# A change to a kernel

A Trainium2 kernel in raw Bass. Each change is traced through the code before it is run; then its result is given, and at the end why.

## The inputs

From the reference program:

~~~python
D_MODEL = 1024
BATCH = 1
SEQ = 512
DEPTH = 1
DEC_BATCH = 1
DEC_SEQ = 64
PAST_LEN = 256
CHUNK = 64
QBLOCK = 128
HEAD_DIM = 64
A_HEADS = 8
A_KV_HEADS = 2
IDX_HEADS = 8
IDX_DIM = 64
B_HEADS = 4
TOPK_MAX = 256
D_FF = -(-8 * D_MODEL // (3 * 256)) * 256
ROPE_THETA = 10000.0
EPS = 1e-6
A_WIDTH = A_HEADS * HEAD_DIM
A_KV_WIDTH = A_KV_HEADS * HEAD_DIM
IDX_Q_WIDTH = IDX_HEADS * IDX_DIM
B_QK_WIDTH = B_HEADS * 2 * HEAD_DIM
B_V_WIDTH = B_HEADS * 2 * HEAD_DIM
IN_SPLITS = (A_WIDTH, A_KV_WIDTH, A_KV_WIDTH, IDX_Q_WIDTH, IDX_DIM, IDX_HEADS,
             B_QK_WIDTH, B_QK_WIDTH, B_V_WIDTH, D_MODEL, D_MODEL)
IN_COLS = sum(IN_SPLITS)
SPLIT_POINTS = tuple(sum(IN_SPLITS[:i + 1]) for i in range(len(IN_SPLITS) - 1))
IDX_SCALE = (IDX_HEADS * IDX_DIM) ** -0.5
ATTN_SCALE = HEAD_DIM ** -0.5
kernel_name = 'hybrid_dsa_diff_stream_encoder_step'
_drawn_inputs = setup_inputs
def setup_inputs(seed: int = 0) -> dict:
    key = jax.random.key(seed)
    ks = jax.random.split(key, 32)
    D = D_MODEL
    def nrm(k, shape, scale):
        return jax.random.normal(k, shape, jnp.float32) * scale
    return {
        'x_prompt': nrm(ks[0], (BATCH, SEQ, D), 1.0),
        'x_sample': nrm(ks[1], (DEC_BATCH, DEC_SEQ, D), 1.0),
        'cache_a_k': nrm(ks[2], (DEPTH, DEC_BATCH, PAST_LEN, A_KV_HEADS, HEAD_DIM), 1.0),
        'cache_a_v': nrm(ks[3], (DEPTH, DEC_BATCH, PAST_LEN, A_KV_HEADS, HEAD_DIM), 1.0),
        'cache_idx_k': nrm(ks[4], (DEPTH, DEC_BATCH, PAST_LEN, IDX_DIM), 1.0),
        'cache_b_k': nrm(ks[5], (DEPTH, DEC_BATCH, PAST_LEN, B_HEADS, 2, HEAD_DIM), 1.0),
        'cache_b_v': nrm(ks[6], (DEPTH, DEC_BATCH, PAST_LEN, B_HEADS, 2 * HEAD_DIM), 1.0),
        'c_prompt': nrm(ks[7], (BATCH, D), 1.0),
        'c_sample': nrm(ks[8], (DEC_BATCH, D), 1.0),
        'w_ada': nrm(ks[9], (DEPTH, D, 6 * D), 0.5 * D ** -0.5),
        'b_ada': nrm(ks[10], (DEPTH, 6 * D), 0.02),
        'g_pre_mix': 1.0 + nrm(ks[11], (DEPTH, D), 0.05),
        'g_post_mix': 1.0 + nrm(ks[12], (DEPTH, D), 0.05),
        'g_pre_ffn': 1.0 + nrm(ks[13], (DEPTH, D), 0.05),
        'g_post_ffn': 1.0 + nrm(ks[14], (DEPTH, D), 0.05),
        'w_in': nrm(ks[15], (DEPTH, D, IN_COLS), D ** -0.5),
        'lam_q1': nrm(ks[16], (DEPTH, HEAD_DIM), 0.1),
        'lam_k1': nrm(ks[17], (DEPTH, HEAD_DIM), 0.1),
        'lam_q2': nrm(ks[18], (DEPTH, HEAD_DIM), 0.1),
        'lam_k2': nrm(ks[19], (DEPTH, HEAD_DIM), 0.1),
        'w_o_a': nrm(ks[20], (DEPTH, A_WIDTH, D), A_WIDTH ** -0.5),
        'w_o_b': nrm(ks[21], (DEPTH, B_V_WIDTH, D), B_V_WIDTH ** -0.5),
        'w_out': nrm(ks[22], (DEPTH, D, D), D ** -0.5),
        'w_gate': nrm(ks[23], (DEPTH, D, D_FF), D ** -0.5),
        'w_up': nrm(ks[24], (DEPTH, D, D_FF), D ** -0.5),
        'w_down': nrm(ks[25], (DEPTH, D_FF, D), D_FF ** -0.5),
    }
def setup_inputs(seed=0):
    import zlib
    import numpy as np
    out = dict(_drawn_inputs(seed))
    spreads = {}
    factors = {'g_post_mix': 3.707, 'g_pre_ffn': 2.902, 'g_post_ffn': 3.882}
    for name, (base, spread) in spreads.items():
        noise = np.random.default_rng([zlib.crc32(name.encode()), seed]).standard_normal(out[name].shape)
        drawn = base * np.exp(spread * noise) if base else spread * noise
        out[name] = __import__('jax').numpy.asarray(drawn.astype(out[name].dtype))
    for name, factor in factors.items():
        out[name] = (out[name] * factor).astype(out[name].dtype)
    return out
~~~

## The kernel

This version passes the check below. Parts that the changes do not touch are left out, as marked.

~~~python
import math
from contextlib import ExitStack
import numpy as np
import concourse.bass as bass
from concourse import mybir
F32 = mybir.dt.float32
F32R = mybir.dt.float32r
ALU = mybir.AluOpType
ACT = mybir.ActivationFunctionType
AX = mybir.AxisListType
P = 128
D = 1024
KC = D // P
NS, NP_ = 64, 512
T = NS + NP_
HALF = T // 2
# ... lines 17 to 32 left out
TAKEN = -3e38
FAR = 1e30
BLK_DOWN = FC // 2
KH = KC // 2
# ... lines 37 to 42 stand in the diff
NMOV = [max(n, 256) for n in NKEY]
NBLK = [-(-n // P) for n in NKEY]
VBLK = [0, 3, 3, 3, 3]
QUSE = [NS, P, P, P, P]
# ... lines 47 to 79 left out
AT = {c: i for i, c in enumerate(CH)}
ROPES = [c for c in CH if c[0] in ("ki", "qi", "kb", "qb", "ka", "qa")]
ROPE_AT = {c: i for i, c in enumerate(ROPES)}
KTILES = [c for c in ROPES if c[0][0] == "k"]
KT_AT = {c: i for i, c in enumerate(KTILES)}
# ... lines 85 to 90 left out
def schedule():
# ... lines 92 to 116 left out
    def spread(chunks, u, periods):
        stream = [(AT[c], k) for c in chunks for k in range(KC)]
        for i, (c, k) in enumerate(stream):
# ... lines 120 to 134 left out
    for _ in rounds:
# ... lines 136 to 186 left out
def build(nc, a, o):
    with ExitStack() as ctx:
        base = -(-nc.sbuf_base // 64) * 64
        at = {"x": base}
        def own_hi_at(a0):
            return -(-(a0 + 2 * KC * T * 4) // 64) * 64
        def sb(name, shape, dt=F32, where=None):
            n = int(np.prod(shape[1:])) * 4
            off = where
            if where is None:
                off = at["x"]
                at["x"] += -(-n // 32) * 32
            assert off + n <= nc.sbuf_usable_end, name
            return nc.alloc_sbuf_tensor_at(name, shape, dt, offset=off), off + n
        cos, _ = sb("cos", [P, T])
        sin, _ = sb("sin", [P, T])
        off_cos, off_sin = base, base + T * 4
        off_cs = at["x"]
        cf, _ = sb("cf", [P, KC, 32])
        row, _ = sb("row", [P, QW])
# ... lines 207 to 212 stand in the diff
        gg, _ = sb("gg", [P, 2, KC, 2])
        ct, _ = sb("ct", [P, KC, 2])
        hmask, _ = sb("hmask", [P, 2])
        wis, _ = sb("wis", [P, 5, IH])
        lam, _ = sb("lam", [P, 3])
        eps, _ = sb("eps", [P, 1])
        nmx, _ = sb("nmx", [P, NU, 2])
        esum, _ = sb("esum", [P, NU, 2])
        rsum, _ = sb("rsum", [P, NU, 2])
        nlr, _ = sb("nlr", [P, 20])
        osq, _ = sb("osq", [P, 20])
        orms, _ = sb("orms", [P, 20])
        top8, _ = sb("top8", [P, 8])
        scratch, _ = sb("scratch", [P, 1])
        shift_g, _ = sb("shift_g", [P, 2])
        shift_u, _ = sb("shift_u", [P, 2])
        raw_off = at["x"]
        raw, _ = sb("raw", [P, RAW, 1024])
        off_whi = at["x"]
        whi, _ = sb("whi", [P, RING, 1024], F32R)
        off_wlo = at["x"]
        wlo, _ = sb("wlo", [P, RING, 1024], F32R)
        h_off = at["x"]
        hh, e1 = sb("hh", [P, KC, T], F32R)
        hl, _ = sb("hl", [P, KC, T], F32R)
        at["x"] += 4 * KC * 2 * 4
        off_l2 = h_off + 2 * KC * HX * 4
        xres = [sb(f"xres{h}", [P, KC, HALF], where=off_l2 + h * KC * HX * 4)[0] for h in range(2)]
        A0 = at["x"]
# ... lines 242 to 245 left out
        oT, _ = sb("oT", [P, KC, T], F32, A0)
# ... lines 247 to 288 left out
        for off in (off_k1, off_z):
            n = off
            for i in range(RAW_A // 2):
                r_, n = sb(f"rawa{len(rawa)}", [P, 1024], F32, n)
                rawa.append(r_)
# ... lines 294 to 303 left out
        x1, _ = sb("x1", [P, KC, T], F32, A0)
# ... lines 305 to 316 left out
        rstd2, _ = sb("rstd2", [P, T], F32, A1)
# ... lines 318 to 321 left out
        acc1, _ = sb("acc1", [P, T], F32, off_cos)
        acc2, _ = sb("acc2", [P, T], F32, off_cs + 64)
        ft, _ = sb("ft", [P, T], F32, off_cos)
        sg, _ = sb("sg", [P, T], F32, off_sin)
        rms3, _ = sb("rms3", [P, T], F32, off_cos)
        rstd3, _ = sb("rstd3", [P, T], F32, off_sin)
# ... lines 328 to 331 left out
        SLOT, TB, FT = 512 * 4, KH * HX * 4, T * 4
# ... lines 333 to 346 left out
        off_k3 = off_ymo + 3 * TB
        assert off_k3 + 2 * SLOT <= off_hf1
        off_op = [(off_k0, off_k0_lo), (off_kk1, off_kk1 + SLOT), (off_kk1 + 2 * SLOT, off_kk1 + 3 * SLOT), (off_k3, off_k3 + SLOT)]
# ... lines 350 to 357 left out
        gt, _ = sb("gt", [P, T], F32, off_cos)
        up, n = sb("up", [P, 2, HX], F32, off_sin)
        assert n <= off_cs + 64
        off_f = [off_own_lo + FT * i for i in range(2)]
        off_f += [off_whi + TB + FT * i for i in range(3)] + [off_wlo + TB + FT * i for i in range(3)]
        off_f += [off_hf1 + FT * i for i in range(8)] + [off_r1 + FT * i for i in range(2)]
        off_f += [off_b[1] + FT * i for i in range(2)] + [off_b[3] + FT * i for i in range(2)]
        assert len(off_f) == FC and off_r1 + 2 * FT <= A1 and off_f[1] + FT <= nc.sbuf_usable_end
# ... lines 366 to 370 left out
        fh = [sb(f"fh{t}", [P, T], F32R, places[t // 2][0] + t % 2 * FT)[0] for t in range(FC)]
# ... lines 372 to 378 left out
        dhi1, n = sb("dhi1", [P, BLK_DOWN * P], F32R, off_s)
        dlo1, n = sb("dlo1", [P, BLK_DOWN * P], F32R, n)
        assert n <= off_t2 + TB
        dhi, dlo = [dhi0, dhi1], [dlo0, dlo1]
# ... lines 383 to 388 stand in the diff
        pj4 = pb("pj", [P, 4, 512])
        pj = [pj4[:, 0:2, :], pj4[:, 2:4, :]]
        lg = pb("lg", [P, 2, 512])
        tb = pb("tb", [P, 512])
        pvb = pb("pvb", [P, 512])
        def sem(name):
            return ctx.enter_context(nc.semaphore(name))
# ... lines 396 to 421 left out
        ada_sb, ada_cols, ada_done = sem("ada_sb"), sem("ada_cols"), sem("ada_done")
        sq_ready, rstd_ready, x1_ready = sem("sq_ready"), sem("rstd_ready"), sem("x1_ready")
# ... lines 424 to 432 left out
                                                sem("o_ready"))
        on_rms, on_ready, osq_ready = sem("on_rms"), sem("on_ready"), sem("osq_ready")
        ot_hi, ot_lo = sem("ot_hi"), sem("ot_lo")
        m_ready, m_hi, m_lo = sem("m_ready"), sem("m_hi"), sem("m_lo")
# ... lines 437 to 442 stand in the diff
        f_ready, f_hi, f_lo = sem("f_ready"), sem("f_hi"), sem("f_lo")
        y7_full, stat_full, rms_ready, shift_ready = sem("y7_full"), sem("stat_full"), sem("rms_ready"), sem("shift_ready")
        sraw_in = [sem(f"sraw_in{i}") for i in range(4)]
        s_ready, st_hi, st_lo, st_full = sem("s_ready"), sem("st_hi"), sem("st_lo"), sem("st_full")
# ... lines 447 to 461 left out
        for s in SCHED:
# ... lines 463 to 466 left out
            elif s[0] == "otr":
                tile("A" if s[2] in OT_ACT else "D", ("otr", s[2]))
        for d in range(KC):
            tile("D", ("ob", d))
            tile("D", ("oa", d))
# ... lines 472 to 474 left out
        takers += ["D"] * N_STD
        T_DN = len(takers)
        takers += ["A"] * KC
        tile_of["stat3"] = len(takers); takers.append("A")
        N_SUM0 = (KC - 1) + (KC - 2)
# ... lines 480 to 485 left out
                who = takers[n - 2]
                pe.wait_ge(pj_act if who == "A" else pj_dve, taken(n - 2, who))
        SPANS = ((1, 0, NS), (0, NS, T))
# ... lines 489 to 494 stand in the diff
            return lg if n == T_DN else pj[n % 2]
        def pj_view(n):
            return bank_of(n)[:, :, 0:HALF]
# ... lines 498 to 565 left out
        def turns_of(eng, c, r):
# ... lines 567 to 569 left out
            eng.tensor_tensor(zc[:, :], z[:, :], cos[:, :], ALU.mult).then_inc(zc_ready, 1)
            eng.tensor_tensor(zs[:, :], zs[:, :], sin[:, :], ALU.mult).then_inc(zs_ready, 1)
# ... lines 572 to 578 left out
            eng.tensor_tensor(ro[:, r % 2, PAST:KEYS], zc[:, :], zs[:, :], ALU.add).then_inc(rope_o, 1)
# ... lines 580 to 723 left out
        def _(act):
            def hi(c):
# ... lines 726 to 728 left out
                act.activation(parts_of(c)[0], raw_of(c), ACT.Copy).then_inc(w_hi, 1)
            def hi_v(k):
                act.wait_ge(rawv_in[k % RAW_V], 16 * (k // RAW_V + 1))
                act.activation(wv_h[:, k, :], rawv[:, k % RAW_V, :], ACT.Copy).then_inc(wv_hi, 1)
# ... lines 733 to 738 left out
            def rows(n):
# ... lines 740 to 742 left out
                act.activation(row[:, :], lg[:, n % 2, 0:QW], ACT.Copy).then_inc(ada_sb, 1)
# ... lines 744 to 748 left out
            def modulate0(kc):
# ... lines 750 to 753 left out
                for w, c0, c1 in SPANS:
                    ins = act.activation(hf0[:, kc % 3, c0:c1], xt[:, kc, c0:c1], ACT.Identity,
                                         bias=ada[:, kc, w:w + 1], scale=gs[:, 0, kc, w:w + 1])
                ins.then_inc(hf_act, 1)
            def modulated_hi(kc):
# ... lines 759 to 762 left out
                act.activation(hh[:, kc, :], hf0[:, kc % 3, :], ACT.Copy).then_inc(h_hi, 1)
# ... lines 764 to 788 left out
            def rope_evac(c):
# ... lines 790 to 797 left out
                act.activation(two(zs[0:64, :]), pj_view(n)[64:128], ACT.Copy).then_inc(pj_act, 1)
            def rope_split(c):
# ... lines 800 to 811 left out
                else:
                    act.activation(q_of(name)[0], ro[:, r % 2, PAST:KEYS], ACT.Copy, scale=q_scale(name)).then_inc(rope_hi, 1)
            def gate_evac(name, d):
# ... lines 815 to 818 left out
                act.activation(two(gz[i % 2][:, :]), pj_view(n), ACT.Copy).then_inc(pj_act, 1)
# ... lines 820 to 829 left out
            def o_hi(i0, i1):
# ... lines 831 to 834 left out
                for kc in OT_ORDER[i0:i1]:
                    if kc == 3:
                        act.wait_ge(pj_dve, taken(tile_of[("otr", 3)], "D"))
                    act.activation(oth[:, kc, :], oT[:, kc, :], ACT.Copy).then_inc(ot_hi, 1)
            ix = 0
            sets = 0
            for s in SCHED:
# ... lines 842 to 849 left out
                elif s[0] == "otr" and s[2] in OT_ACT:
                    tile = tile_of[("otr", s[2])]
                    act.wait_ge(pj_full, full(tile))
                    act.activation(oT[:, s[2], NS:T], pj[tile % 2][:, 0, :], ACT.Copy)
                    act.activation(oT[:, s[2], 0:NS], pj[tile % 2][:, 1, 0:NS], ACT.Copy).then_inc(pj_act, 1)
# ... lines 855 to 860 left out
                elif s[0] == "v":
# ... lines 862 to 864 left out
                    act.activation(two(vt[:, blk, :]), pj[tile_of[("v", t)] % 2][:, :, 0:VH], ACT.Copy)\
# ... lines 866 to 869 left out
                elif s[0] == "idx":
# ... lines 871 to 874 left out
                    act.activation(ee[:, 0, ix % 2, 0:NKEY[t]], lg[:, ix % 2, 0:NKEY[t]], ACT.Relu)\
                       .then_inc(ix_relu, 1)
                    ix += 1
                elif s[0] == "exp":
# ... lines 879 to 885 left out
                    for m in range(2):
                        src = lg[:, m, 0:NKEY[t]] if diff else ee[:, u % 3, m, 0:NKEY[t]]
                        ins = act.activation(ee[:, u % 3, m, 0:NKEY[t]], src, ACT.Exp, bias=nmx[:, u, m:m + 1],
                                             scale=-1.0, accum_out=esum[:, u, m:m + 1])
# ... lines 890 to 892 left out
                elif s[0] == "tr" and not (s[2] and s[1] < 20):
# ... lines 894 to 897 left out
                    act.activation(pt[:, sets % 3, 0:NBLK[t] * P], tb[:, 0:NBLK[t] * P], ACT.Copy)\
# ... lines 899 to 902 left out
                elif s[0] == "bnorm":
                    squares(19)
                    act.wait_ge(osq_ready, 20)
                    act.activation(orms[:, :], osq[:, :], ACT.Sqrt, bias=eps[:, 0:1], scale=1.0 / P)\
# ... lines 907 to 911 left out
            for d in range(KC):
# ... lines 913 to 916 left out
                act.activation(mh[:, d, :], mt[:, :], ACT.Copy).then_inc(m_hi, 1)
                hi(AT[("wo", d)] + RING)
            def y_tile(n, d, sq):
                act.wait_ge(pj_full, full(n))
                act.activation(two(sq[:, d, :]), pj_view(n), ACT.Square).then_inc(ysq_ready, 1)
                gained(ymo[:, d, :], 0, n, d, 0)
                gained(ymo[:, d, :], 0, n, d, 1).then_inc(pj_act, 1)
            def gained(dst, norm, n, d, h):
                for w, c0, c1 in HALF_SPANS[h]:
                    ins = act.activation(dst[:, c0:c1], bank_of(n)[:, h, c0 - h * HALF:c1 - h * HALF], ACT.Copy,
                                         scale=gg[:, norm, d, w:w + 1])
                return ins
            def rms_half(h):
                act.activation(rms1[:, COLS[h]], S_BANK[h], ACT.Sqrt, bias=eps[:, 0:1], scale=1.0 / D).then_inc(rms_ready, 1)
            def square_free(d):
                if d >= 3:
                    act.wait_ge(acc_ready, N_SUM0 + d - 2)
            def f_tile(n, d):
                act.wait_ge(pj_full, full(n))
                square_free(d)
                act.activation(two(sq2[d % 3][:, :]), pj_view(n), ACT.Square).then_inc(ysq_ready, 1)
# ... lines 938 to 940 left out
            def last_tile(n, d, h):
                act.wait_ge(last_full, h + 1)
                square_free(d)
                act.activation(sq2[d % 3][:, h * HALF:(h + 1) * HALF], pj[n % 2][:, h, 0:HALF], ACT.Square)\
# ... lines 945 to 950 stand in the diff
            act.wait_ge(gg_ready, 2)
            for d in range(KC - 2):
                ada_period(KC + d)
# ... lines 954 to 957 left out
            for h in range(2):
                for d in (KC - 2, KC - 1):
# ... lines 960 to 964 left out
                    act.activation(sq1[:, d, COLS[h]], pj[n % 2][:, h, 0:HALF], ACT.Square).then_inc(ysq_ready, 1)
                    ins = gained(ymo[:, d, :], 0, n, d, h)
                    if h:
                        ins.then_inc(pj_act, 1)
# ... lines 969 to 974 stand in the diff
                act.wait_ge(x1_ready, h * KC // 2 + kc // 2 + 1)
                for w, c0, c1 in HALF_SPANS[h]:
                    ins = act.activation(hf1[h][:, kc, c0 - h * HALF:c1 - h * HALF], x1[:, kc, c0:c1], ACT.Copy,
                                         scale=gs[:, 1, kc, w:w + 1])
                ins.then_inc(hf_act, 1)
                act.wait_ge(hf_act, KC // 2 + h * KC + kc + 1)
                act.activation(hh2[h][:, kc, :], hf1[h][:, kc, :], ACT.Copy).then_inc(h_hi, 1)
# ... lines 982 to 989 left out
            for kc in range(KC):
                scaled(1, kc)
                if kc == 4:
                    act.wait_ge(rstd_ready, 2)
# ... lines 994 to 997 left out
            def operand_hi(i, k):
                src = operand(act, i, k)
                operand_free(act, i, k)
                act.activation(op_hi[k][:, :], src, ACT.Copy).then_inc(st_hi, 1)
            def t_split(k):
# ... lines 1003 to 1006 left out
                elif name == "T4":
                    act.wait_ge(pj_full, full(T_GU + 2))
                act.activation(t_h[name][:, :, :], t_f[name], ACT.Copy).then_inc(t_hi, 1)
            for c in (C_GU + 2, C_GU + 3):
                hi(c)
            operand_hi(0, 0)
            act.wait_ge(rstd_ready, 3)
            act.wait_ge(stat_full, 4)
            rms_half(1)
            def std_silu(t):
                act.wait_ge(pj_dve, taken(T_GU + 2 * t, "D"))
                for w, c0, c1 in SPANS:
                    ins = act.activation(sg[:, c0:c1], sg[:, c0:c1], ACT.Silu, bias=shift_g[:, w:w + 1])
# ... lines 1020 to 1032 left out
            def silu(i):
                act.wait_ge(gt_ready, i + 1)
                for w, c0, c1 in SPANS:
                    ins = act.activation(gt[:, c0:c1], gt[:, c0:c1], ACT.Silu, bias=gbuf[:, 2, HALF + w:HALF + w + 1])
                ins.then_inc(sg_ready, 1)
            def copy_p1(i):
# ... lines 1039 to 1041 left out
                act.activation(vbuf[:, 1, :], tb[:, 0:HX], ACT.Copy).then_inc(p1_out, 1)
            def hi_down(d, k):
# ... lines 1044 to 1049 left out
                act.activation(dhi[k][:, :], rawd[:, k, :], ACT.Copy).then_inc(d_hi, 1)
            def f_whole(t0, t1):
                for t in range(t0, t1):
                    act.wait_ge(f_ready, t + 1)
                    act.wait_ge(st_full, made(N_PAIR - 1, FH_AFTER[t]))
                    act.activation(fh[t][:, :], fx[t][:, :], ACT.Copy).then_inc(f_hi, 1)
# ... lines 1056 to 1073 left out
            act.activation(scratch[:, 0:1], eps[:, 0:1], ACT.Sqrt)
# ... lines 1075 to 1082 left out
        def _(pool):
            pool.memset(cf[:, :, :], 0.0).then_inc(consts, 1)
            pool.memset(ones[:, :], 1.0).then_inc(consts, 1)
            pool.memset(eps[:, :], EPS).then_inc(consts, 1)
# ... lines 1087 to 1119 left out
            pool.memset(hf1[0][:, :, HALF:HX], 0.0).then_inc(pads, 1)
            pool.wait_ge(acc_zero, 1)
            def squares(n, d, acc, sq):
                pool.wait_ge(ysq_ready, n * (KC + 2) + d + 1)
                if d:
                    pool.wait_ge(acc_ready, (N_SUM0 if n else KC - 1) + d)
                pool.tensor_tensor(acc[:, :], acc[:, :], sq, ALU.add).then_inc(acc_ready, 1)
# ... lines 1127 to 1135 left out
            for i in range(N_PAIR):
                if i:
                    pool.wait_ge(st_full, made(i - 1, 5))
                for k in POOL_LO:
                    src = operand(pool, i, k)
                    pool.wait_ge(st_hi, whole(i, k))
# ... lines 1142 to 1147 stand in the diff
                pool.wait_ge(down_in[k], 16 * (d + 1))
                pool.wait_ge(d_hi, 2 * d + k + 1)
                wait_down(pool, d - 1, k)
                pool.tensor_tensor(dlo[k][:, :], rawd[:, k, :], dhi[k][:, :].bitcast(F32), ALU.subtract)\
                    .then_inc(d_lo, 1)
            for d in range(KC - 1):
                lo_down(d + 1, 0)
                lo_down(d + 1, 1)
                squares(1, d, acc2, sq2[d % 3][:, :])
        @block.vector
        def _(v):
# ... lines 1159 to 1164 left out
            def ada_columns(n):
                v.wait_ge(ada_cols, n + 1)
                got = tb[:, 0:QW].rearrange("p (b j c) -> p j b c", b=2, j=4)
                runs = [(0, 4)] if n >= 2 else [(0, 2), (2, 4)]
                for j0, j1 in runs:
                    g, m = ADA_SETS[n][j0], 2 * (j1 - j0)
                    ins = v.tensor_tensor(ada[:, g:g + m, :].rearrange("p (j b) c -> p j b c", b=2), got[:, j0:j1, :, 0:2],
                                          bada[:, g:g + m, :].rearrange("p (j b) c -> p j b c", b=2), ALU.add)
                ins.then_inc(ada_done, 1)
            def scale0(half):
                v.wait_ge(ada_done, half + 1)
                k0, k1 = 4 * half, 4 * half + 4
                for w in range(2):
                    v.scalar_tensor_tensor(out=gs[:, 0, k0:k1, w], in0=ada[:, KC + k0:KC + k1, w], scalar=1.0,
                                           in1=gains[:, 0, k0:k1], op0=ALU.add, op1=ALU.mult).then_inc(gs_ready, 1)
            def normalise(kc):
                v.tensor_tensor(xt[:, kc, :], xt[:, kc, :], rstd0[:, :], ALU.mult).then_inc(xn_ready, 1)
            v.wait_ge(sq_ready, 2)
            v.tensor_tensor(acc0[:, :], sq0[:, 0, :], sq0[:, 1, :], ALU.add).then_inc(acc_ready, 1)
            for kc in range(2, KC):
                v.wait_ge(sq_ready, kc + 1)
                v.wait_ge(acc_ready, kc - 1)
                v.tensor_tensor(acc0[:, :], acc0[:, :], sq0[:, kc, :], ALU.add).then_inc(acc_ready, 1)
            v.wait_ge(misc_in, 16 * 5)
            link(v.tensor_tensor(lamv[:, 0:2, :], lamv[:, 0:2, :], lamv[:, 2:4, :], ALU.mult))
            v.tensor_reduce(lam[:, 0:2], lamv[:, 0:2, :], AX.X, ALU.add).then_inc(lam_dots, 1)
            v.wait_ge(pj_act, taken(tile_of["stat0"], "A"))
            v.reciprocal(rstd0[:, :], rms0[:, :]).then_inc(rstd_ready, 1)
            v.wait_ge(rstd_ready, 1)
# ... lines 1194 to 1197 left out
            def gain_scale(n, sc):
                for w in range(2):
                    v.scalar_tensor_tensor(out=gs[:, n, :, w], in0=ada[:, sc:sc + KC, w], scalar=1.0,
                                           in1=gains[:, 2 * n, :], op0=ALU.add, op1=ALU.mult).then_inc(mod_ready, 1)
# ... lines 1202 to 1206 left out
            def modulate0(kc):
# ... lines 1208 to 1211 left out
                for w, c0, c1 in SPANS:
                    ins = v.tensor_scalar(hf0[:, kc % 3, c0:c1], xt[:, kc, c0:c1], gs[:, 0, kc, w:w + 1], ada[:, kc, w:w + 1],
                                          ALU.mult, ALU.add)
# ... lines 1215 to 1238 left out
            link(v.tensor_scalar(lam[:, 2:3], lam[:, 2:3], -1.0, -LAM_INIT, ALU.mult, ALU.add))
# ... lines 1240 to 1245 left out
            def rope_lo_part(c):
# ... lines 1247 to 1249 left out
                if name in KT_AT:
                    dst = kz_of(name)
                    for m in range(2):
                        ins = v.scalar_tensor_tensor(out=dst[:, 1, m, :], in0=ro[:, r % 2, :], scalar=hmask[:, m:m + 1],
                                                     in1=dst[:, 0, m, :].bitcast(F32), op0=ALU.mult, op1=ALU.subtract)
                    ins.then_inc(rope_lo, 1)
                else:
                    qh, ql = q_of(name)
                    v.scalar_tensor_tensor(out=ql, in0=ro[:, r % 2, PAST:KEYS], scalar=q_scale(name), in1=qh.bitcast(F32),
                                           op0=ALU.mult, op1=ALU.subtract).then_inc(rope_lo, 1)
# ... lines 1260 to 1265 left out
            for s in SCHED:
# ... lines 1267 to 1290 left out
                elif s[0] == "idx":
# ... lines 1292 to 1295 left out
                    if h == 0:
                        v.tensor_scalar(m, r, wis[:, t, 0:1], None, ALU.mult).then_inc(ix_acc, 1)
                    else:
                        v.wait_ge(ix_acc, ix)
                        v.scalar_tensor_tensor(out=m, in0=r, scalar=wis[:, t, h:h + 1], in1=m, op0=ALU.mult,
                                               op1=ALU.add).then_inc(ix_acc, 1)
# ... lines 1302 to 1314 left out
                elif s[0] == "qk":
# ... lines 1316 to 1319 left out
                    if diff:
                        if t:
                            link(v.memset(lg[0:64, :, n - 64:n], FAR))
                        v.tensor_reduce(nmx[:, u, :], lg[:, :, 0:n], AX.X, ALU.min).then_inc(mx_ready, 1)
# ... lines 1324 to 1350 left out
                elif s[0] == "pv":
# ... lines 1352 to 1354 left out
                    if diff:
                        if u == 0:
                            v.wait_ge(ix_full, 32)
                        v.tensor_scalar(ob[:, u, :], pvb[:, 0:P], rsum[:, u, 0:1], None, ALU.mult).then_inc(o_ready, 1)
# ... lines 1359 to 1374 left out
            def gain_gate(n, gt):
                for w in range(2):
                    v.tensor_tensor(gg[:, n, :, w], ada[:, gt * KC:gt * KC + KC, w], gains[:, 2 * n + 1, :],
                                    ALU.mult).then_inc(gg_ready, 1)
            def ada_ends(n):
                ada_columns(n)
                v.wait_ge(ada_done, n + 1)
# ... lines 1382 to 1387 left out
            for d in range(KC):
# ... lines 1389 to 1394 left out
                v.tensor_tensor(two(gb), pj_view(n), two(gb), ALU.mult).then_inc(pj_dve, 1)
                v.wait_ge(pj_full, full(n + 1))
                v.tensor_tensor(two(ga), pj_view(n + 1), two(ga), ALU.mult).then_inc(pj_dve, 1)
                v.wait_ge(pj_dve, taken(n + 1, "D"))
# ... lines 1399 to 1401 left out
                v.tensor_tensor(mt[:, :], ga, gb, ALU.add).then_inc(m_ready, 1)
            for n in range(3, 5):
                ada_ends(n)
            def product(h, i):
                r2 = rstd1[:, COLS[h]].unsqueeze(1).to_broadcast([P, 2, HALF])
                y2 = ymo[:, 2 * i:2 * i + 2, COLS[h]]
                v.tensor_tensor(y2, y2, r2, ALU.mult).then_inc(yr_ready, 1)
            def residual(h, i):
                v.wait_ge(yr_ready, h * KC // 2 + i + 1)
                v.tensor_tensor(x1[:, 2 * i:2 * i + 2, COLS[h]], ymo[:, 2 * i:2 * i + 2, COLS[h]],
                                xres[h][:, 2 * i:2 * i + 2, :], ALU.add).then_inc(x1_ready, 1)
            def inverse(dst, n, h):
                v.wait_ge(rms_ready, 2 * n + h + 1)
                v.reciprocal(dst[:, COLS[h]], rms1[:, COLS[h]]).then_inc(rstd_ready, 1)
                v.wait_ge(rstd_ready, 2 + 2 * n + h)
# ... lines 1417 to 1436 left out
            for h in range(2):
                if h:
                    ada_ends(5)
                v.wait_ge(ysq_ready, KC + 2 * h)
# ... lines 1441 to 1460 left out
            def first_half(h):
                g, u = pj[T_GU % 2], pj[(T_GU + 1) % 2]
                if h == 0:
                    v.wait_ge(first_full, 1)
                    v.tensor_tensor(sg[:, COLS[0]], g[:, 0, 0:HALF], rstd2[:, COLS[0]], ALU.mult).then_inc(first_out, 1)
                    v.tensor_tensor(ft[:, COLS[0]], u[:, 0, 0:HALF], rstd2[:, COLS[0]], ALU.mult).then_inc(first_out, 1)
                else:
                    v.wait_ge(pj_full, full(T_GU + 1))
                    v.tensor_tensor(sg[:, COLS[1]], g[:, 1, 0:HALF], rstd2[:, COLS[1]], ALU.mult)
                    v.tensor_copy(shift_g[:, :], g[:, 1, HALF:HALF + 2]).then_inc(pj_dve, 1)
                    v.tensor_tensor(ft[:, COLS[1]], u[:, 1, 0:HALF], rstd2[:, COLS[1]], ALU.mult)
                    v.tensor_copy(shift_u[:, :], u[:, 1, HALF:HALF + 2]).then_inc(pj_dve, 1)
# ... lines 1473 to 1488 left out
            def f_made(t, gate_, up_):
                v.wait_ge(sg_ready, t + 1)
                if t < 2:
                    parts = [(fx[t][:, c0:c1], up_[:, c0:c1], gate_[:, c0:c1], shift_u[:, w:w + 1]) for w, c0, c1 in SPANS]
                else:
                    parts = [(fx[t][:, 0:NS], up_[:, 0, 0:NS], gate_[:, 0:NS], up_[:, 1, HALF + 1:HX]),
                             (fx[t][:, NS:HALF], up_[:, 0, NS:HALF], gate_[:, NS:HALF], up_[:, 1, HALF:HALF + 1]),
                             (fx[t][:, HALF:T], up_[:, 1, 0:HALF], gate_[:, HALF:T], up_[:, 1, HALF:HALF + 1])]
                for to, x, y, shift in parts:
                    ins = v.scalar_tensor_tensor(out=to, in0=x, scalar=shift, in1=y, op0=ALU.add, op1=ALU.mult)
# ... lines 1499 to 1512 left out
            v.wait_ge(pj_dve, taken(T_GU + 1, "D"))
# ... lines 1514 to 1519 left out
            v.tensor_tensor(two(sg[:, :]), pj_view(n), two(rstd2[:, :]), ALU.mult)
            v.tensor_copy(shift_g[:, :], pj[n % 2][:, 1, HALF:HX]).then_inc(pj_dve, 1)
# ... lines 1522 to 1525 left out
            v.tensor_tensor(two(ft[:, :]), pj_view(n + 1), two(rstd2[:, :]), ALU.mult)
            v.tensor_copy(shift_u[:, :], pj[(n + 1) % 2][:, 1, HALF:HX]).then_inc(pj_dve, 1)
# ... lines 1528 to 1531 left out
            v.wait_ge(pj_dve, taken(T_GU + 3, "D"))
# ... lines 1533 to 1540 left out
            def combine(i):
                p1 = vbuf[:, 1, :].unsqueeze(1).to_broadcast([P, 2, HX])
                u3 = p1
                u2 = gbuf[:, 0, :].unsqueeze(1).to_broadcast([P, 2, HX])
                v.wait_ge(p1_out, i + 1)
                v.wait_ge(st_full, made(i, 2))
                v.tensor_tensor(gbuf[:, 0:2, :], p1, lg[:, :, 0:HX], ALU.add).then_inc(u2_c11, 1)
                v.wait_ge(st_full, made(i, 4))
                v.wait_ge(u2_c11, i + 1)
                v.tensor_tensor(vbuf[:, :, :], u2, pj4[:, 1:3, 0:HX], ALU.add).then_inc(u4_u3, 1)
# ... lines 1551 to 1554 left out
                v.tensor_tensor(up[:, :, :], u3, pj4[:, 0:2, 0:HX], ALU.add).then_inc(c21_c22, 1)
                v.wait_ge(st_full, made(i, 6))
                v.wait_ge(sg_ready, i + 2)
                v.tensor_tensor(gbuf[:, 2, :], vbuf[:, 0, :], pvb[:, 0:HX], ALU.add).then_inc(c12_out, 1)
                v.wait_ge(c12_out, i + 1)
                v.tensor_tensor(two(gt[:, :]), gbuf[:, 1:3, 0:HALF], two(rstd2[:, :]), ALU.mult).then_inc(gt_ready, 1)
                v.wait_ge(c21_c22, i + 1)
                v.tensor_tensor(up[:, :, 0:HALF], up[:, :, 0:HALF], two(rstd2[:, :]), ALU.mult).then_inc(up_ready, 1)
# ... lines 1563 to 1590 left out
            rest_of_f(8, 14)
            v.wait_ge(up_ready, N_PAIR)
            f_made(FC - 1, gt, up)
            rest_of_f(14, FC)
# ... lines 1595 to 1605 stand in the diff
                        y2 = ymix[i][:, :, c0:c1]
                        v.tensor_tensor(y2, y2, r2, ALU.mult).then_inc(yr3_ready, 1)
                    if i:
                        y2, x2 = ymix[i - 1][:, :, c0:c1], x1[:, 2 * i - 2:2 * i, c0:c1]
                        v.wait_ge(yr3_ready, pairs * h + i)
                        v.tensor_tensor(x2, y2, x2, ALU.add).then_inc(x2_ready, 1)
        @block.tensor
        def _(pe):
            mm = pe.matmul
            def ada_chunk(k):
# ... lines 1616 to 1628 left out
                for j in range(4):
                    ins = mm(lg[32 * j:32 * j + 32, n % 2, 0:QW], cf[:, kc, :], w[:, j * QW:(j + 1) * QW], start=(kc == 0),
                             stop=(kc == KC - 1))
                ins.then_inc(ada_used, 1)
            def ada_rows(n):
                pe.wait_ge(ada_sb, n + 1)
                if n:
                    pe.wait_ge(ada_done, n)
                for k in range(QW // P):
                    ins = pe.transpose(tb[:, k * P:(k + 1) * P], row[:, k * P:(k + 1) * P], ident[:, :])
                ins.then_inc(ada_cols, 1)
            def stat(tile, blocks_, waits):
                pj_free(pe, tile)
                for i, x in enumerate(blocks_):
                    pe.wait_ge(*waits[i])
                    for h in range(2):
                        ins = mm(pj[tile % 2][:, h, 0:HALF], ones[:, :], x[:, h * HALF:(h + 1) * HALF], start=(i == 0),
                                 stop=(i == len(blocks_) - 1))
                ins.then_inc(pj_full, 1)
            def blocks(c, tile, kcs, xh, xl, first, last):
                for kc in kcs:
                    b = kc * P
                    for w, x in ((whi, xh), (whi, xl), (wlo, xh)):
                        for h in range(2):
                            ins = mm(pj[tile % 2][:, h, 0:HALF], w[:, slot(c), b:b + P], x[:, kc, h * HALF:(h + 1) * HALF],
# ... lines 1654 to 1656 left out
            def half_blocks(c, tile, kc, xh, xl, h, n=HALF):
                b = kc * P
                whole, rest = parts_of(c)
                for i, (w, x) in enumerate(((whole, xh), (whole, xl), (rest, xh))):
                    ins = mm(pj[tile % 2][:, h, 0:n], w[:, b:b + P], x, start=(kc == 0 and i == 0),
# ... lines 1662 to 1674 left out
            for k in range(KC):
                ada_chunk(k)
                if k == 2:
                    stat(tile_of["stat0"], [acc0], [(acc_ready, KC - 1)])
# ... lines 1679 to 1692 left out
            def outputs(src, dst):
# ... lines 1694 to 1699 left out
                for t in range(5):
                    to = pj[tile % 2][:, 0, P * (t - 1):P * t] if t else pj[tile % 2][:, 1, 0:P]
                    ins = pe.transpose(to, ob[:, 5 * src + 4 - t, :], ident[:, :])
# ... lines 1703 to 1705 left out
            for s in SCHED:
# ... lines 1707 to 1732 left out
                elif s[0] == "idx":
# ... lines 1734 to 1739 left out
                    logits(pe, lg[:, ix % 2, 0:NMOV[t]], qi_h[:, j, :], qi_l[:, j, :], ki, m, t).then_inc(ix_full, 1)
# ... lines 1741 to 1769 left out
                elif s[0] == "pv":
# ... lines 1771 to 1776 left out
                    for m in range(1 if diff else 2):
# ... lines 1778 to 1781 left out
                        for b in range(NBLK[t]):
                            ins = mm(pvb[:, at_:at_ + P], pt[:, n % 3, b * P:(b + 1) * P],
                                     vt[:, VBLK[t] + b, col:col + P], start=(b == 0), stop=(b == NBLK[t] - 1))
                        ins.then_inc(pt_used, 1)
            for d in range(KC):
# ... lines 1787 to 1789 left out
                for i, name in enumerate(("ob", "oa")):
# ... lines 1791 to 1796 left out
                    for n, kc in enumerate(kcs):
# ... lines 1798 to 1801 left out
            def stat_half(h, blocks_, waits):
                for i, x in enumerate(blocks_):
                    pe.wait_ge(*waits[i])
                    ins = mm(S_BANK[h], ones[:, :], x[:, COLS[h]], start=(i == 0), stop=(i == len(blocks_) - 1))
                ins.then_inc(stat_full, 1)
            def stat1(h):
                stat_half(h, [acc1, sq1[:, KC - 2, :], sq1[:, KC - 1, :]],
                          [(acc_ready, N_SUM0), (ysq_ready, KC - 1 + 2 * h), (ysq_ready, KC + 2 * h)])
# ... lines 1810 to 1843 left out
            def gu_half(q, kc, h):
                return half_blocks(C_GU + q, T_GU + q, kc, hh2[h][:, kc, 0:HALF + 2 * h], hl2[h][:, kc, 0:HALF + 2 * h], h, HALF + 2 * h)
# ... lines 1846 to 1872 left out
            def product(i, k):
                wait_operand_lo(pe, i, k)
                bank = (tb, lg[:, 0, :], lg[:, 1, :], pj4[:, 1, :], pj4[:, 2, :], pj4[:, 0, :], pvb)[k]
# ... lines 1876 to 1879 left out
                elif k == 3:
                    pe.wait_ge(pj_dve, taken(T_GU + N_STD - 1, "D"))
# ... lines 1882 to 1884 left out
                for b in range(KH):
                    for j, (w, x) in enumerate(((op_hi, 0), (op_hi, 1), (op_lo, 0))):
                        ins = mm(bank[:, 0:HX], w[k][:, b * P:(b + 1) * P], moving[name][x][:, b, :],
# ... lines 1888 to 1892 left out
            pe.wait_ge(u2_c11, N_PAIR)
            def down_block(tile, k, b, h):
                kc = BLK_DOWN * k + b
                for w, x in ((dhi, fh), (dhi, fl), (dlo, fh)):
# ... lines 1897 to 1902 stand in the diff
                    pe.wait_ge(sem_, n)
                    ins = mm(pj[tile_of["stat3"] % 2][:, h, 0:HALF], ones[:, :], x[:, h * HALF:(h + 1) * HALF],
                             start=(i == 0), stop=(i == 1))
                ins.then_inc(stat3_full, 1)
            for d in range(KC - 1):
# ... lines 1908 to 1912 left out
                for k in range(2):
                    wait_down_lo(pe, d, k)
                    for b in range(BLK_DOWN):
# ... lines 1916 to 1918 left out
                        for w, x in ((dhi, fh), (dhi, fl), (dlo, fh)):
                            for h in range(2):
                                ins = mm(bank_of(tile)[:, h, 0:HALF], w[k][:, b * P:(b + 1) * P],
                                         x[kc][:, h * HALF:(h + 1) * HALF],
# ... lines 1923 to 1926 left out
            for h in range(2):
                for k in range(2):
                    if h == 0:
                        wait_down_lo(pe, KC - 1, k)
                    for b in range(BLK_DOWN):
                        ins = down_block(tile, k, b, h)
                        if h == 1 and (k, b) == (0, 4):
# ... lines 1934 to 1940 stand in the diff
    pe.matmul(dst, qh[:, q], kt[:, 0, m, k], start=True, stop=False)
    pe.matmul(dst, ql[:, q], kt[:, 0, m, k], start=False, stop=False)
    return pe.matmul(dst, qh[:, q], kt[:, 1, m, k], start=False, stop=True)
def pair(a, b):
# ... lines 1945 to 1952 left out
C_GB = C_GA + D
# ... lines 1954 to 1959 left out
W_ROW = {name: i for i, (name, _) in enumerate(IN_CHUNKS)}
# ... lines 1961 to 1963 left out
def kernel(**inputs):
# ... lines 1965 to 2000 left out
    arrays = {
# ... lines 2002 to 2009 left out
        "ident": _np.eye(P, dtype=_np.float32),
# ... lines 2011 to 2020 left out
    y = r["out_yT"].reshape(D, T).T
# ... lines 2022 to 2026 left out
    res = [y[NS:].reshape(1, NP_, D), y[:NS].reshape(1, NS, D)]
# ... lines 2028 to 2033 left out
~~~

## The check

Each version is built for the chip and then run in the instruction-level simulator with its race detector on. The run must end, and the outputs must be finite and agree with the reference within bounds. A version can fail by a data race, a semaphore race, a deadlock, NaN or inf, wrong values, a read of memory that it has not written, or a refusal by the build. The simulator fills memory that was never written with NaN and refuses most reads of bytes that still belong to an earlier tile.

## Change 1, to the kernel above

~~~diff
--- before.py
+++ after.py
@@ -37,6 +37,7 @@
 N_STD = 4
 N_PAIR = FC - N_STD // 2
 HX = HALF + 2
+TOK = HALF // 3
 QCOL = [0] + [NS + P * i for i in range(4)]
 KCOL = [0] + [PAST + NS] * 4
 NKEY = [PAST + NS, P, 2 * P, 3 * P, 4 * P]
@@ -207,6 +208,7 @@
         ident, _ = sb("ident", [P, P])
         ones, _ = sb("ones", [P, P])
         ada, _ = sb("ada", [P, 48, 2])
+        off_bada = at["x"]
         bada, _ = sb("bada", [P, 48, 2])
         gains, _ = sb("gains", [P, 4, KC])
         gs, _ = sb("gs", [P, 2, KC, 2])
@@ -383,6 +385,9 @@
         off_y = [raw_off, raw_off + 2 * FT, off_b[1] + TB, off_b[3] + TB]
         ymix = [sb(f"ymix{i}", [P, 2, T], F32, off_y[i])[0] for i in range(KC // 2)]
         sq2 = [sb(f"sq2_{i}", [P, T], F32, at_)[0] for i, at_ in enumerate((own_hi_at(A0), off_k0_lo + SLOT, off_k3))]
+        tokr = orms[0:TOK, :]
+        small_id, _ = sb("small_id", [P, TOK], F32, off_bada)
+        rdiag, _ = sb("rdiag", [TOK, 3, TOK], F32, off_k3 + FT)
         g_raw = nc.dram_tensor("g_raw", (KC, P, 2, T), F32, kind="Internal").ap()
         def pb(name, shape):
             return ctx.enter_context(nc.psum_tensor(name, shape, F32))
@@ -437,6 +442,7 @@
         ysq_ready, acc_ready, acc_zero = sem("ysq_ready"), sem("acc_ready"), sem("acc_zero")
         yr_ready = sem("yr_ready")
         last_full, last_out = sem("last_full"), sem("last_out")
+        stat_sum, diag_ready, small_id_ready = sem("stat_sum"), sem("diag_ready"), sem("small_id_ready")
         stat3_full, rms3_ready, yr3_ready, x2_ready = (sem("stat3_full"), sem("rms3_ready"), sem("yr3_ready"),
                                                        sem("x2_ready"))
         gg_ready = sem("gg_ready")
@@ -489,6 +495,8 @@
         HALF_SPANS = (((1, 0, NS), (0, NS, HALF)), ((0, HALF, T),))
         COLS = (slice(0, HALF), slice(HALF, T))
         S_BANK = (pvb[:, 0:HALF], lg[:, 0, 0:HALF])
+        def stat_bank(i):
+            return (tb, lg[:, 0, :])[i]
         def two(ap):
             return ap.rearrange("p (a b) -> p a b", a=2)
         def bank_of(n):
@@ -945,6 +953,10 @@
                    .then_inc(ysq_ready, 1)
                 gained(ymix[d // 2][:, d % 2, :], 1, n, d, h).then_inc(last_out, 1)
                 act.wait_ge(stat3_full, h + 1)
+                if h:
+                    act.wait_ge(stat_sum, 2)
+                    act.activation(tokr[:, 3:6], tokr[:, 0:3], ACT.Sqrt, bias=eps[0:TOK, 0:1], scale=1.0 / D).then_inc(rms3_ready, 1)
+                    return
                 act.activation(rms3[:, h * HALF:(h + 1) * HALF], pj[tile_of["stat3"] % 2][:, h, 0:HALF], ACT.Sqrt,
                                bias=eps[:, 0:1], scale=1.0 / D).then_inc(rms3_ready, 1)
             act.activation(scratch[:, 0:1], eps[:, 0:1], ACT.Sqrt)
@@ -969,6 +981,7 @@
                 act.wait_ge(stat_full, h + 1)
                 rms_half(h)
             act.wait_ge(ada_done, 4)
+            act.activation(small_id[:, :], ident[:, 0:TOK], ACT.Copy).then_inc(small_id_ready, 1)
             act.activation(hf1[1][:, :, HALF:HALF + 2], ada[:, 3 * KC:4 * KC, :], ACT.Copy).then_inc(shift_ready, 1)
             act.wait_ge(pads, 1)
             def scaled(h, kc):
@@ -1142,6 +1155,7 @@
                     operand_free(pool, i, k)
                     pool.tensor_tensor(op_lo[k][:, :], src, op_hi[k][:, :].bitcast(F32), ALU.subtract).then_inc(st_lo, 1)
                 if i == 0:
+                    pool.wait_ge(small_id_ready, 1)
                     pool.memset(acc2[:, :], 0.0).then_inc(acc_zero, 1)
                     pool.wait_ge(acc_zero, 2)
             def lo_down(d, k):
@@ -1595,11 +1609,25 @@
             v.wait_ge(pj_act, taken(T_DN + KC - 2, "A"))
             for h in range(2):
                 c0, c1 = h * HALF, (h + 1) * HALF
-                v.wait_ge(rms3_ready, h + 1)
-                v.reciprocal(rstd3[:, c0:c1], rms3[:, c0:c1]).then_inc(rstd_ready, 1)
-                v.wait_ge(rstd_ready, 6 + h)
+                if h == 0:
+                    v.wait_ge(rms3_ready, 1)
+                    v.reciprocal(rstd3[:, c0:c1], rms3[:, c0:c1]).then_inc(rstd_ready, 1)
+                    v.wait_ge(rstd_ready, 6)
+                    r_ = rstd3[:, c0:c1]
+                else:
+                    v.wait_ge(stat3_full, 2)
+                    v.tensor_copy(tokr[:, 9:12], stat_bank(0)[0:TOK, 0:3]).then_inc(stat_sum, 1)
+                    v.wait_ge(stat_sum, 1)
+                    v.tensor_tensor(tokr[:, 0:3], tokr[:, 9:12], stat_bank(1)[0:TOK, 0:3], ALU.add).then_inc(stat_sum, 1)
+                    v.wait_ge(rms3_ready, 2)
+                    v.reciprocal(tokr[:, 6:9], tokr[:, 3:6]).then_inc(rstd_ready, 1)
+                    v.wait_ge(rstd_ready, 7)
+                    v.tensor_tensor(rdiag[:, :, :], small_id[0:TOK, :].unsqueeze(1).to_broadcast([TOK, 3, TOK]),
+                                    tokr[:, 6:9].unsqueeze(2).to_broadcast([TOK, 3, TOK]), ALU.mult).then_inc(diag_ready, 1)
+                    v.wait_ge(stat3_full, 3)
+                    r_ = pvb[:, 0:HALF]
                 v.wait_ge(last_out, h + 1)
-                r2 = rstd3[:, c0:c1].unsqueeze(1).to_broadcast([P, 2, HALF])
+                r2 = r_.unsqueeze(1).to_broadcast([P, 2, HALF])
                 pairs = KC // 2
                 for i in range(pairs + 1):
                     if i < pairs:
@@ -1897,6 +1925,15 @@
                     ins = mm(pj[tile % 2][:, h, 0:HALF], w[k][:, b * P:(b + 1) * P], x[kc][:, h * HALF:(h + 1) * HALF],
                              start=(kc == 0 and w is dhi and x is fh), stop=(kc == FC - 1 and w is dlo))
                 return ins
+            def stat_tokens():
+                for i, (x, sem_, n) in enumerate(((acc2, acc_ready, N_SUM0 + KC - 1), (sq2[(KC - 1) % 3], ysq_ready, 2 * KC + 3))):
+                    pe.wait_ge(sem_, n)
+                    for b in range(3):
+                        c0 = HALF + b * TOK
+                        ins = mm(stat_bank(i)[0:TOK, b:b + 1], x[:, c0:c0 + TOK], ones[:, 0:1], start=True, stop=True)
+                ins.then_inc(stat3_full, 1)
+                pe.wait_ge(diag_ready, 1)
+                mm(pvb[:, 0:HALF], ones[0:TOK, :], rdiag.rearrange("t a b -> t (a b)"), start=True, stop=True).then_inc(stat3_full, 1)
             def stat3(h):
                 for i, (x, sem_, n) in enumerate(((acc2[:, :], acc_ready, N_SUM0 + KC - 1),
                                                   (sq2[(KC - 1) % 3][:, :], ysq_ready, 2 * KC + 2 + h))):
@@ -1934,7 +1971,7 @@
                             pj_free(pe, tile_of["stat3"])
                             stat3(0)
                 ins.then_inc(last_full, 1)
-            stat3(1)
+            stat_tokens()
 def logits(pe, dst, qh, ql, kt, m, t):
     n = NMOV[t]
     q, k = slice(QCOL[t], QCOL[t] + P), slice(KCOL[t], KCOL[t] + n)
~~~

### Trace

1. Hunks in order.
   - Constants: `TOK = HALF // 3`. T = 576, HALF = 288, TOK = 96.
   - Layout: `off_bada = at["x"]`, recorded just before `bada` [P, 48, 2].
   - Layout: `tokr` is a view of `orms[0:96, :]`. `small_id` [P, 96] sits at `off_bada`. `rdiag` [96, 3, 96] sits at `off_k3 + FT`.
   - Semaphores: `stat_sum`, `diag_ready` and `small_id_ready` are added.
   - `stat_bank(i)` names `tb` and `lg[:, 0, :]`.
   - ScalarE, `last_tile`: for h = 1, Sqrt runs on `tokr` instead of a [P, 288] bank.
   - ScalarE after `rms_half(1)`: `ident[:, 0:TOK]` is copied into `small_id`.
   - GpSimd: a wait on `small_id_ready` goes before the memset of `acc2`.
   - VectorE tail: half 1 uses per-token sums, a diagonal, and `pvb` as the broadcast factor.
   - TensorE: `stat_tokens()` replaces `stat3(1)`.

2. Sizes. `bada` is 48*2*4 = 384 bytes per partition and `small_id` is 96*4 = 384 bytes, so `small_id` covers `bada` exactly and nothing after it. `rdiag` takes 3*96*4 = 1152 bytes. FT is 2304, so it ends at off_k3 + 3456. `assert off_k3 + 2 * SLOT <= off_hf1`, with SLOT = 2048, leaves room to off_k3 + 4096. `sq2[2]` at `off_k3` ends at off_k3 + 2304, where `rdiag` begins. No overlap.

3. Why is `ident` copied at all? `acc2` is at `off_cs + 64`. `cf` takes 8*32*4 = 1024 bytes. `row` takes QW*4; the view `b=2, j=4` over 32-column groups of `cf` gives QW = 256, so 1024 bytes. `ident` thus starts at off_cs + 2048, and `acc2` runs to off_cs + 2368, over the first 320 bytes of `ident`. The copy must precede the memset: `pool.wait_ge(small_id_ready, 1)` sits directly before `pool.memset(acc2...)`, and ScalarE increments `small_id_ready` on the copy. That side is closed.

4. Who still reads `bada` when `small_id` is written? `ada_columns(n)` on VectorE reads `bada[:, g:g + m, :]`, m = 8 groups for one run of four j with b = 2. There are 48 groups, so six sets, n = 0..5, and together they read all of `bada`. Each set's last instruction increments `ada_done`, so a value of 4 means that sets 0 to 3 are done and leaves sets 4 and 5.

5. Where do sets 4 and 5 run? `for n in range(3, 5): ada_ends(n)` runs sets 3 and 4 before the post-mix products. Set 5 runs in the later loop: `for h in range(2): if h: ada_ends(5)`, after the half-0 work of that loop on VectorE. So the last read of `bada` waits for the second trip of the VectorE loop.

6. What holds the ScalarE write? The printed lines are `act.wait_ge(stat_full, h + 1)`, `rms_half(h)`, then `act.wait_ge(ada_done, 4)` and the copy into `small_id`. The direct wait covers only sets 0 to 3. Could `stat_full` = 2 carry set 5? `stat1(1)` waits for `acc_ready` at N_SUM0 and `ysq_ready` at KC + 1 and KC + 2. N_SUM0 = 7 + 6 = 13: seven additions into `acc0` at the start by VectorE, and six into `acc1`. `ysq_ready` is incremented by ScalarE's squares. None of these needs set 5's VectorE read.

7. Could TensorE carry it? `ada_rows(n)` waits for `ada_done >= n`, so the transposes of set 5 need `ada_done` = 5 and only prove set 4. Set 5's VectorE read comes after those transposes, behind `ada_cols` = 6. A later overwrite of `tb` would need to wait for that read, but `S_BANK` is `pvb` and `lg[:, 0]`, so the statistics do not touch `tb`. No printed edge from set 5's read reaches ScalarE before its copy.

8. Could a left-out line carry it? The nearest stretches of ScalarE code left out before the copy are 954-957 and 960-964. A wait there for `ada_done` 6 would make the printed wait for 4 redundant. The printed lines show no such edge, and the engines run independently, synchronising only through semaphores, as the Trainium skill's architecture page states. VectorE reaches set 5 only after its half-0 work; ScalarE needs just its half-1 squares and the statistic. No printed wait orders set 5's read before the copy.

9. Consequence if the write lands first: set 5 would add identity columns instead of bias to `ada`, which then feeds the FFN output gain. If it lands second, values survive. The race detector reports either schedule.

10. Remaining places: `stat_tokens`. Output `stat_bank(i)[0:96, b:b+1]`, stationary `x[:, c0:c0+96]` with c0 = 288, 384, 480, moving `ones[:, 0:1]`. Last column 575, in bounds. Each matmul has `start=True` and nothing accumulates, so a cleared written bit of another column does no harm, as the Trainium skill's PSUM page says that only bits, not data, are cleared. Two banks hold the two partial sums and VectorE adds them, first copying one to SBUF so that no instruction has two PSUM tensor inputs.

11. Diagonal. `rdiag[t, b, u]` = identity[t, u] * r[t, b]; ones over 96 rows times it gives r at column b*96 + u, matching the token order. N = 288 fits one bank. The product then takes `ymix` in SBUF and `pvb` in PSUM: one PSUM tensor input.

12. Semaphore values. `stat3_full`: 1 from `stat3(0)`, 2 from the sums, 3 from the broadcast. VectorE waits for 2, then 3; ScalarE waits for 2. `stat_sum` goes to 1 and 2, both from VectorE, with a wait between. `rms3_ready` 2 follows the Sqrt, `rstd_ready` 7 the reciprocal, and `diag_ready` 1 releases TensorE. The chain TensorE, VectorE, ScalarE, VectorE, TensorE has no cycle. `ysq_ready` 2*KC + 3 is what `stat3(1)` waited for.

13. Forecast. The tail traces as consistent. The one fault found is the placement of `small_id` over `bada` behind a wait for 4 of 6 sets, with nothing printed that orders `ada_columns(5)` before the copy. A data race is forecast, with wrong values as the lesser alternative if the detector did not stop it first. The reservation is an unseen wait on ScalarE.

Verdict before the run: it fails with a data race (chance of passing: 14 in 100).

### Result

The version read memory that it had not written, or went out of bounds.

~~~text
RuntimeError: Attempt to read data for sbuf tensor bada_56 (id: 13) accessed memory that's potentially conflicting with
  - small_id_252 (line 201, 
~~~

## Trying a fix

Steps 4 to 8 found this: the refused read of `bada_56`, conflicting with `small_id_252`, fits `ada_columns(5)` after the copy; the message is cut after "line 201". A repair that leaves `small_id` over `bada` must put the copy after set 5's read without delaying `scaled(0, kc)`, on which VectorE may depend.

~~~diff
--- before.py
+++ after.py
@@ -982,5 +982,4 @@
                 rms_half(h)
             act.wait_ge(ada_done, 4)
-            act.activation(small_id[:, :], ident[:, 0:TOK], ACT.Copy).then_inc(small_id_ready, 1)
             act.activation(hf1[1][:, :, HALF:HALF + 2], ada[:, 3 * KC:4 * KC, :], ACT.Copy).then_inc(shift_ready, 1)
             act.wait_ge(pads, 1)
@@ -1023,4 +1022,6 @@
             for c in (C_GU + 2, C_GU + 3):
                 hi(c)
+            act.wait_ge(ada_done, 6)
+            act.activation(small_id[:, :], ident[:, 0:TOK], ACT.Copy).then_inc(small_id_ready, 1)
             operand_hi(0, 0)
             act.wait_ge(rstd_ready, 3)
~~~

`ada_done` at 6 counts every read of `bada`, and the copy now waits for it. By then `scaled(1, kc)` has needed half 1 of `x1`, which likely follows `ada_ends(5)` on VectorE, so the wait should not deadlock. GpSimd still waits for `small_id_ready` before it clears `acc2` over `ident`. What remains is a fault further on in the tail, such as the per-column sums in PSUM or an unseen user of `tb` or `lg`. Chance of passing: 82 in 100.

The patched version passed the check.

The pass confirms that the copy's new place and the wait for `ada_done` 6 suffice, and that the tail raises no second fault in this check; the patched version was not run on a chip. The patch cures the fault: the wait counts the last printed read of `bada`. It gives up the copy's early place, since `small_id` must now follow `ada_columns(5)`. Placing `small_id` in bytes free by then would also do, but no printed line shows such a place. That the new wait would not deadlock rested on left-out lines; the pass shows that it does not.

## Why change 1 failed

The rule is that the first write of a buffer laid over another must be ordered after every earlier instruction's read of the old buffer, here by a wait that counts the last read or by a chain of waits through other engines. Nothing printed orders the copy after `ada_columns(5)`, and the simulator refused the read of `bada` that came after it. Before the change nothing printed lay over `bada`, so the wait for 4 had only to cover the values of `ada` that ScalarE was about to read.

A chip can be harmed too (not run): the Trainium skill's architecture page says that engines synchronise only through semaphores. A late read would take identity values as bias.

The trace in hindsight. Steps 4 to 8 reached the cause; step 9 chose the wrong class. "The race detector reports either schedule" was assumed. The check's text says that the simulator also refuses most reads of bytes that still belong to an earlier tile, so it tracks which tile holds which bytes. The run ended with such a refusal and not with a race report.

The printed code made that order likely. ScalarE goes from `rms_half(1)` to the copy past only the wait for 4, while VectorE reaches `ada_ends(5)` only after its half-0 work, which seems to wait for `rms_ready` through `inverse` (that loop body is left out). Step 13 repeated the error by weighing only wrong values as the alternative.

Steps 10 to 12 found no second fault, in line with the patched version, which passes with those lines as they were.

To carry over. When a new buffer is laid over one still in use, compare the wait before its first write with the count after the old buffer's last read (here 4 against 6), and where the wait falls short, look for a chain through other engines that orders the two. If the old name is read after that write, and the write is ordered before the read, expect this simulator to refuse the read rather than report a race.
